# A change to a kernel

A Trainium2 kernel in Tile. Each change is traced through the code before it is run; then its result is given, and at the end why.

## The inputs

From the reference program:

~~~python
D_MODEL = 1024
BATCH = 1
SEQ = 128
DEPTH = 2
DEC_BATCH = 1
DEC_SEQ = 512
PAST_LEN = 128
GRID_W = 64
ROPE_BASE = 10000.0
EPS = 1e-6
Q_BLOCK = 128
H_A = 4
DK_A = 64
DV_A = 128
GATE_RANK = 16
GATE_TAU = 16.0
CHUNK = 64
W_A = H_A * DV_A
H_B = 8
Q_RANK = 384
KV_RANK = 256
NOPE_B = 64
ROPE_B = 32
V_B = 64
QK_B = NOPE_B + ROPE_B
W_B = H_B * V_B
H_C = 4
D_C = 64
W_C = H_C * 2 * D_C
D_FF = 4 * D_MODEL
N_BRANCH = 3
IN_WIDTHS = (H_A * DK_A, H_A * DK_A, W_A, W_A, 2 * GATE_RANK, Q_RANK, KV_RANK, ROPE_B, H_C * 2 * D_C, H_C * 2 * D_C, W_C, N_BRANCH * D_MODEL)
IN_COLS = sum(IN_WIDTHS)
kernel_name = 'hybrid_gla_mla_diff_prefix_dit_step'
~~~

The reference program's inputs, by name, type and shape:

~~~text
x_prompt: float32 [1, 128, 1024]
x_sample: float32 [1, 512, 1024]
state_gla: float32 [1, 2, 2, 4, 64, 128]
cache_mla_ckv: float32 [1, 2, 128, 256]
cache_mla_krope: float32 [1, 2, 128, 32]
cache_diff_k: float32 [1, 2, 128, 4, 2, 64]
cache_diff_v: float32 [1, 2, 128, 4, 128]
c: float32 [1, 1024]
c_ctx: float32 [1024]
w_mod: float32 [2, 1024, 6144]
b_mod: float32 [2, 6144]
g_norm1: float32 [2, 1024]
g_norm2: float32 [2, 1024]
w_in: float32 [2, 1024, 6848]
w_gla_a2: float32 [2, 2, 16, 256]
b_gla_a: float32 [2, 2, 256]
g_gla_out: float32 [2, 128]
g_mla_qa: float32 [2, 384]
g_mla_kva: float32 [2, 256]
w_mla_uq: float32 [2, 384, 768]
w_mla_uk: float32 [2, 256, 512]
w_mla_uv: float32 [2, 256, 512]
g_mla_q: float32 [2, 96]
g_mla_k: float32 [2, 96]
g_diff_q: float32 [2, 64]
g_diff_k: float32 [2, 64]
lam_qk: float32 [2, 4, 64]
g_diff_sub: float32 [2, 128]
w_o_gla: float32 [2, 512, 1024]
w_o_mla: float32 [2, 512, 1024]
w_o_diff: float32 [2, 512, 1024]
w_out: float32 [2, 1024, 1024]
w_mlp1: float32 [2, 1024, 4096]
w_mlp2: float32 [2, 4096, 1024]
~~~

## The kernel

This version passes the check below. Parts that the changes do not touch are left out, as marked.

~~~python
import math
from contextlib import ExitStack, contextmanager
import numpy as np
import concourse.bacc as bacc
import concourse.bass as bass
import concourse.tile as tile
from concourse import mybir
from concourse.bass_utils import run_bass_kernel_spmd
F32 = mybir.dt.float32
F32R = mybir.dt.float32r
I32 = mybir.dt.int32
U8 = mybir.dt.uint8
# ... lines 13 to 18 left out
DEPTH = 2
NL = 512
NP = 128
T = NL + NP
EPS = 1e-6
GRID_W = 64
HALVES = ((0, 256), (256, 640))
# ... lines 26 to 32 stand in the diff
    "rowb": ("tab", 1), "tabmq": ("tab", 1), "tabmk": ("tab", 1), "lampr": ("tab", 1),
    "krn": ("tab", 1), "aan": ("tab", 1), "krg": ("tab", 1), "krc": ("tab", 1), "sskr": ("tab", 1),
# ... lines 35 to 39 left out
    "gla_q": ("gla", 1), "gla_k": ("gla", 1), "gla_es": ("gla", 1), "gla_p": ("gla", 10), "gla_v": ("gla", 5),
# ... lines 41 to 47 stand in the diff
    "tabdq": ("dif", 1), "tabdk": ("dif", 1), "df_q": ("dif", 5), "df_k": ("dfr", 5), "df_v": ("dif", 10),
    "df_sq": ("dif", 1), "df_q0": ("dif", 2), "df_q1": ("dif", 2), "df_k0": ("dif", 2), "df_k1": ("dif", 2), "df_kl": ("dif", 2),
# ... lines 50 to 56 stand in the diff
class Net:
    def __init__(self, nc, tc, a):
        self.nc, self.tc, self.a = nc, tc, a
    def S(self, shape, dt, name):
        pool, bufs = TAGS[name] if name in TAGS else ("small", 2)
        return self.pools[pool].tile(list(shape), dt, name=name, tag=name, bufs=bufs)
    def P(self, shape, name):
        if name not in PSB[self.psn]:
            name = "g"
        return self.ps.tile(list(shape), F32, name=name, tag=name, bufs=PSB[self.psn][name])
    def load_w(self, src, shape):
        nc = self.nc
        c = "wx"[self.turn % 2] if "w2" in self.open else "w"
        self.turn += 1
        raw = self.S(shape, F32, c + "raw")
        nc.sync.dma_start(raw, src)
# ... lines 73 to 79 stand in the diff
        mm = self.nc.tensor.matmul
        mm(out, wh, xh, start=first, stop=False)
        mm(out, wh, xl, start=False, stop=False)
        mm(out, wl, xh, start=False, stop=last)
    def gemm(self, out, ws, hs, c0, c1):
        n = len(hs)
        for k in range(n):
            (wh, wl), (xh, xl) = ws[k], hs[k]
            self.mm3(out, wh, wl, xh[:, c0:c1], xl[:, c0:c1], k == 0, k == n - 1)
# ... lines 89 to 100 left out
        for _ in range(3):
# ... lines 102 to 107 left out
        nc.vector.tensor_tensor(lo, src, hi.bitcast(F32), op=ALU.subtract)
    def fill(self, n):
        while n > 0 and self.fillq:
            if next(self.fillq[0], self) is self:
                self.fillq.pop(0)
            else:
                n -= 1
    @staticmethod
    def drain(g):
        for _ in g:
            pass
# ... lines 119 to 143 left out
    def cond(self):
# ... lines 145 to 147 left out
        th = self.S([128, 16], F32, "cth")
        nc.scalar.activation(th, self.csil, AF.Tanh, scale=0.5)
        nc.vector.scalar_tensor_tensor(self.csil, th, 1.0, self.csil, op0=ALU.add, op1=ALU.mult)
        nc.vector.tensor_scalar(self.csil, self.csil, 0.5, None, op0=ALU.mult)
    def cond_rows(self):
        nc = self.nc
        cb = self.S([128, 2, 1024], F32, "condb")
        for s in range(2):
            for q in range(2):
                p = self.P([128, 512], "g")
                for j in range(4):
                    c = self.csil[:, s * 8 + q * 4 + j:][:, 0:1]
                    nc.tensor.matmul(p[:, j * 128:j * 128 + 128], c.to_broadcast([128, 128]), self.ident)
                nc.scalar.copy(cb[:, s, q * 512:q * 512 + 512], p)
        self.condb = cb
    def mod_tile(self, l, i, buf="modw"):
        nc = self.nc
        w = self.S([128, 1024], F32, buf)
        nc.sync.dma_start(w, self.a["wmod"][l, i])
        for s in range(2):
            junk = self.S([128, 1024], mybir.dt.bfloat16, "mjunk")
            nc.vector.tensor_tensor_reduce(
                out=junk, in0=w, in1=self.condb[:, s], scale=1.0, scalar=0.0,
                op0=ALU.mult, op1=ALU.add, accum_out=self.modv[l][:, i, s:s + 1])
        if i % 4 == 3:
            self.mod_fin(l, i - 3, 4)
    def mod_first(self, b, kind):
        nc = self.nc
        p = self.P([128, 512], "g")
        for j in range(2):
            w = self.S([128, 4, 512], F32, "mraw")
            nc.sync.dma_start(w, self.a["wmods"][kind, b, j])
            for k in range(4):
                nc.tensor.matmul(p[0:2], self.csil[:, j * 4 + k::8], w[:, k], start=(j + k == 0), stop=(j + k == 4))
        row = self.S([2, 512], F32, "mrow")
        nc.scalar.copy(row, p[0:2])
        p = self.P([128, 4, 2], "g")
        for i in range(4):
            nc.tensor.transpose(p[:, i], row[:, i * 128:i * 128 + 128], self.ident[0:2, 0:2])
        i0 = kind * 8 + b * 4
        nc.vector.tensor_copy(self.modv[0][:, i0:i0 + 4], p)
        self.mod_fin(0, i0, 4)
    def mod_fin(self, l, i0, n):
        nc = self.nc
        kind = i0 // 8
# ... lines 193 to 196 left out
        if kind in (1, 4):
# ... lines 198 to 203 left out
    def mod_some(self, n):
        for _ in range(n):
            if self.pending:
                self.mod_tile(*self.pending.pop(0))
    def stat_begin(self):
        self.sq = self.S([128, T], F32, "sqacc")
# ... lines 210 to 226 left out
    def norm_scale(self, half):
# ... lines 228 to 231 left out
        st = bc[:, 384:384 + nt]
# ... lines 233 to 271 left out
    def rope_tables(self, which):
        nc = self.nc
        for nm, g0, n, o in which:
            cs = self.S([128, 4, 2, n], F32, f"tab{nm}")
# ... lines 276 to 286 left out
    def rotate(self, out, x, tab, tt, grp, n, eng):
        cs = self.tab[tab]
        q = n // 4
        t1 = self.S([128, grp, n], F32, f"rt1_{n}")
        t2 = self.S([128, grp, n], F32, f"rt2_{n}")
        eng.tensor_tensor(t1, x, cs[:, tt, 0].unsqueeze(1).to_broadcast([128, grp, n]), op=ALU.mult)
        for b in range(2):
            for hf in range(2):
                i0 = hf * 2 * q + (1 - b) * q
                o0 = hf * 2 * q + b * q
                eng.tensor_tensor(
                    t2[:, :, o0:o0 + q], x[:, :, i0:i0 + q],
                    cs[:, tt, 1, o0:o0 + q].unsqueeze(1).to_broadcast([128, grp, q]), op=ALU.mult)
        eng.tensor_tensor(out, t1, t2, op=ALU.add)
# ... lines 301 to 307 left out
        for tt in range(5):
# ... lines 309 to 315 left out
    def proj_nat(self, l, idx, h, outs, tag=("g", "f")):
        nc = self.nc
        w = [self.load_w(self.a["wn"][l, idx, j], [128, 4, 256]) for j in range(2)]
        ws = [(w[k // 4][0][:, k % 4], w[k // 4][1][:, k % 4]) for k in range(8)]
        for tt in range(5):
            p = self.P([128, 512], tag[tt % len(tag)])
            self.gemm_nat(p[:, :256], ws, h, tt * 128)
            nc.scalar.copy(outs[tt], p[:, :256])
            yield
    def gla_gates(self, l):
# ... lines 326 to 330 left out
        for tt in range(5):
            pt = self.P([128, 512], "gt")
# ... lines 333 to 338 left out
            nc.vector.scalar_tensor_tensor(e[:, tt], m[tt], 2.0, z, op0=ALU.mult, op1=ALU.subtract)
            nc.scalar.activation(e[:, tt], e[:, tt], AF.Exp)
        nc.scalar.activation(e, e, AF.Ln, bias=1.0)
        for tt in range(5):
            nc.vector.tensor_tensor(m[tt], m[tt], e[:, tt], op=ALU.subtract)
        self.g = m
    def gla_qk(self, l, h):
# ... lines 346 to 348 left out
        for hd in range(4):
# ... lines 350 to 356 stand in the diff
                    nc.scalar.mul(self.qd[r:r + 64, hd, c0:c1], p[0:64, :n], 0.125)
                    nc.vector.tensor_copy(self.kd[r:r + 64, hd, c0:c1], p[64:128, :n])
    def gla_r(self, l, h, js):
        nc = self.nc
        for j in js:
            w = self.load_w(self.a["wfm"][l, 4 + j], [128, 8, 128])
# ... lines 363 to 387 left out
    def gla_state(self, l):
        nc = self.nc
        st = self.S([128, 4, 4, 128], F32, "gla_es")
        st = [st[:, c] for c in range(4)]
# ... lines 392 to 416 left out
        for i in range(3):
            for r, c, n in ((0, i, i + 1), (64, 3 - i, 2 - i)):
                for hd in range(4):
                    nc.vector.scalar_tensor_tensor(
                        st[n][r:r + 64, hd], st[c][r:r + 64, hd], et[r:r + 64, c, hd:hd + 1],
                        ds[c][r:r + 64, hd], op0=ALU.mult, op1=ALU.add)
        self.st = st
    def gla_chunk(self, l, c):
        nc = self.nc
        cs = slice(c * 128, c * 128 + 128)
        pi, pf = self.PI[c], self.PF[c]
        q, k = self.qd[:, :, cs], self.kd[:, :, cs]
# ... lines 429 to 431 left out
        for li, h in enumerate(LEVELS + (1,)):
            n = 64 // h
# ... lines 434 to 442 stand in the diff
            k5, q5 = lv(kt, h), lv(qt, h)
            ki, qi = lv(k, h), lv(q, h)
            for r, u in ((0, 1), (64, 0)):
                rs = slice(r, r + 64)
                nc.vector.tensor_tensor(q5[rs, :, :, u], qi[rs, :, :, u], d5[rs, :, :, u], op=ALU.mult)
                if h == 1:
                    nc.scalar.mul(q5[rs, :, :, 1 - u], qi[rs, :, :, 1 - u], 2.0)
                    nc.gpsimd.memset(k5[rs, :, :, u], 0.0)
                    nc.vector.tensor_copy(k5[rs, :, :, 1 - u], ki[rs, :, :, 1 - u])
            if h > 1:
                nc.vector.tensor_tensor(kt, k, dt, op=ALU.mult)
            p = self.P([128, 4, 128], "go")
# ... lines 455 to 468 left out
        for hd in range(4):
# ... lines 470 to 472 left out
        sq = self.S([128, 4, 128], F32, "gla_o")
# ... lines 474 to 481 left out
        for hd in range(4):
            nc.tensor.transpose(p[:, hd], on[:, hd], self.ident)
        y = self.S([128, 4, 128], F32, "ya")
        nc.sync.dma_start(y, self.yr[:, :, cs])
        nc.vector.scalar_tensor_tensor(y, p, self.ghalf, y, op0=ALU.mult, op1=ALU.mult)
        nc.sync.dma_start(self.yd[0][:, :, cs], y)
    def gla_chunks(self, l):
        self.qz = {}
        for h in LEVELS:
# ... lines 491 to 494 left out
            nc.gpsimd.memset(zv[64:128, :, :, 1], 0.0)
# ... lines 496 to 502 stand in the diff
        gens = [self.proj_tail(l, h), self.proj_nat(l, 2, h, self.kvn),
                self.proj_nat(l, 3, h, [q[:, 0:256] for q in self.qdn])]
        for g in gens:
            for _ in range(2):
                next(g)
        for g in gens:
            self.drain(g)
    def mla_latent(self, l):
        nc = self.nc
        ss = self.S([128, 3, 5], F32, "mla_ss")
        for tt in range(5):
# ... lines 514 to 522 left out
        for tt in range(5):
# ... lines 524 to 528 left out
        for i in range(5):
# ... lines 530 to 533 left out
            hi = self.S([128, n], F32R, "latq" if isq else "latk")
# ... lines 535 to 538 left out
            pv = p.rearrange("p a b -> p (a b)")
# ... lines 540 to 553 left out
            else:
                self.ckvT.append((hi, lo))
# ... lines 556 to 560 left out
        nc.scalar.activation(j[:, :32], krc, AF.Square, accum_out=self.sskr[:, 4:5])
        gk = self.row[:, 160:192]
        for tt in range(4):
            self.rotate(self.krg[:, tt:tt + 1], self.krn[:, tt:tt + 1], "mk", tt, 1, 32, nc.gpsimd)
        nc.gpsimd.tensor_tensor(self.krg[:, 4], krc, gk, op=ALU.mult)
        nc.gpsimd.tensor_tensor(self.krg[:, 5], self.krn[:, 4], gk, op=ALU.mult)
    def mla_keys(self, l, grp):
# ... lines 568 to 575 stand in the diff
        rk = self.S([128, 6, 4], F32, "mla_rk")
        rq = self.S([128, 5, 4], F32, "mla_rq")
        self.up[grp] = (qn, kn, rq)
        for kt in range(6):
            p = self.P([128, 512], "g")
            self.gemm_nat(p[:, 0:256], wks, self.ckvT, kt * 128)
# ... lines 582 to 591 stand in the diff
            yield
        self.rsqrt(rk.rearrange("p a b -> p (a b)"), ssk.rearrange("p a b -> p (a b)"), 1.0 / 96, 24)
        for kt in range(6):
# ... lines 595 to 597 left out
                rk[:, kt].unsqueeze(2).to_broadcast([128, 4, 64]), op=ALU.mult)
# ... lines 599 to 617 stand in the diff
                    self.row[:, 128:160].unsqueeze(1).to_broadcast([128, 4, 32]), op=ALU.mult)
            qn.append(q)
            yield
        self.rsqrt(rq.rearrange("p a b -> p (a b)"), ssq.rearrange("p a b -> p (a b)"), 1.0 / 96, 20)
        nc.vector.tensor_scalar(rq, rq, 96.0 ** -0.5, None, op0=ALU.mult)
    def mla_values(self, l, grp):
        nc = self.nc
        w = self.load_w(self.a["wuv"][l, grp], [128, 2, 256])
# ... lines 626 to 636 left out
    def softmax(self, sc, rq, out, tag):
        nc = self.nc
        nm = self.S([128, 1], F32, f"sm_m")
        ax = AX.XY if len(sc.shape) == 3 else AX.X
        nc.vector.tensor_reduce(out=nm, in_=sc, axis=ax, op=ALU.max, negate=True)
        b = self.S([128, 1], F32, f"sm_b")
        nc.vector.tensor_tensor(b, nm, rq, op=ALU.mult)
        s = self.S([128, 1], F32, f"sm_s{tag}")
        nc.scalar.activation(out, sc, AF.Exp, bias=b, scale=rq, accum_out=s)
        return s
    def mla_stack(self, grp, hd):
        nc, gqk = self.nc, self.gqk
        qn, kn, rq = self.up[grp]
        p = self.P([128, 512], "t")
        for tt in range(4):
            nc.tensor.transpose(p[0:96, tt * 128:tt * 128 + 128], qn[tt][:, hd], self.ident)
        qh = self.S([96, T], F32R, "mla_qh")
        ql = self.S([96, T], F32R, "mla_ql")
# ... lines 655 to 658 left out
        for tt in range(4):
            nc.tensor.transpose(p[0:96, tt * 128:tt * 128 + 128], kn[tt][:, hd], self.ident)
        kh = self.S([96, T + 128], F32R, "mla_kh")
        kl = self.S([96, T + 128], F32R, "mla_kl")
# ... lines 663 to 672 left out
        return qh, ql, kh, kl
    def mla_scores(self, grp, hd, qp, stk):
        nc = self.nc
        qh, ql, kh, kl = stk
        rq = self.up[grp][2]
        pts = []
        for qt in (2 * qp, 2 * qp + 1):
            cs = slice(qt * 128, qt * 128 + 128)
            sc = self.P([128, 2, 512], "sc")
            for j in range(2):
                ks = slice(j * 320, j * 320 + 320)
                self.mm3(sc[:, j, 0:320], qh[:, cs], ql[:, cs], kh[:, ks], kl[:, ks], True, True)
            pt = self.S([128, T], F32, "pt")
# ... lines 686 to 698 stand in the diff
            pts.append(pt)
        return pts
    def mla_values_dot(self, hd, qp, pts, pv):
        nc = self.nc
        e, pr = hd % 2, hd // 2
        o = pv[:, qp * 256:qp * 256 + 256]
        for k0 in (0, 2, 4):
# ... lines 706 to 712 left out
            th = self.S([128, 512], F32R, "mla_th")
            tl = self.S([128, 512], F32R, "mla_tl")
            n = nk * 256
            nc.scalar.copy(th[:, :n], p[:, :n])
            nc.vector.tensor_tensor(tl[:, :n], p[:, :n], th[:, :n].bitcast(F32), op=ALU.subtract)
            for i in range(nk):
                kt = k0 + i
                vw = self.vv[kt][:, pr, 2 * e:2 * e + 2].rearrange("p a b -> p (a b)")
                nc.tensor.matmul(o, vw, th[:, i * 256:i * 256 + 256], start=(kt == 0), stop=False)
                nc.tensor.matmul(o, vw, tl[:, i * 256:i * 256 + 256], start=False, stop=(kt == 4))
    def mla_prompt(self, grp, hd, stk, pp):
# ... lines 724 to 731 stand in the diff
    def mla_prompt_dot(self, pr, pp, yb, o):
        nc = self.nc
        p = self.P([128, 512], "t")
        for e in range(2):
            nc.tensor.transpose(p[:, e * 128:e * 128 + 128], pp[:, e], self.ident)
        th = self.S([128, 512], F32R, "mla_th")
        tl = self.S([128, 512], F32R, "mla_tl")
        nc.scalar.copy(th[:, 0:256], p[:, 0:256])
        nc.vector.tensor_tensor(tl[:, 0:256], p[:, 0:256], th[:, 0:256].bitcast(F32), op=ALU.subtract)
# ... lines 741 to 752 stand in the diff
                yb[main:main + 64, 512:640], pv[main:main + 64, cs], tmp[main:main + 64], op=ALU.add)
        nc.sync.dma_start(self.yd[1][:, o], yb)
    def mla_attend(self, l):
        nc = self.nc
        steps = [(g, hd, qp) for g in range(2) for hd in range(4) for qp in range(2)]
        stk = {(0, 0): self.mla_stack(0, 0)}
        pts = {0: self.mla_scores(0, 0, 0, stk[0, 0])}
        ups, later = self.mla_keys(l, 1), None
        for i, (g, hd, qp) in enumerate(steps):
            if qp == 0 and i + 2 < len(steps):
                n = steps[i + 2][:2]
                if n == (1, 0):
                    self.drain(ups)
                stk[n] = self.mla_stack(*n)
            if i + 1 < len(steps):
                n = steps[i + 1]
                pts[i + 1] = self.mla_scores(*n, stk[n[:2]])
            if hd % 2 == 0 and qp == 0:
                yb = self.S([128, T], F32, "yb")
                pp = self.S([128, 2, 128], F32, "mla_pp")
            if qp == 0:
                pv = self.P([128, 512], "y")
                self.mla_prompt(g, hd, stk[g, hd], pp[:, hd % 2])
            self.mla_values_dot(hd, qp, pts.pop(i), pv)
# ... lines 777 to 787 stand in the diff
                nc.scalar.copy(tmp[main:main + 64], pv[oth:oth + 64])
                nc.vector.tensor_tensor(
                    yb[main:main + 64, 0:512], pv[main:main + 64], tmp[main:main + 64], op=ALU.add)
                if hd % 2:
                    later = (hd // 2, pp, yb, g * 2 + hd // 2)
# ... lines 793 to 797 left out
    def diff_proj(self, l, ch, i, h):
        r = [self.S([128, 256], F32, f"df_{'qkv'[i]}") for t in range(5)]
        self.raw[ch, i] = r
        return self.proj_nat(l, 4 + ch * 3 + i, h, r, ("f",) if ch else ("g", "f"))
    def diff_prep(self, l, ch, i):
        nc = self.nc
        x = self.raw[ch, i]
        tab, g0 = (("dq", 0), ("dk", 64))[i]
        ss = self.S([128, 5, 4], F32, "df_ss")
# ... lines 807 to 816 stand in the diff
        for tt in range(5):
            x4 = x[tt].rearrange("p (a b) -> p a b", a=4)
            if tt < 4:
                self.rotate(x4, x4, tab, tt, 4, 64, nc.vector if i == 0 else nc.gpsimd)
            else:
                nc.vector.tensor_tensor(
                    x4, x4, self.row[:, g0:g0 + 64].unsqueeze(1).to_broadcast([128, 4, 64]), op=ALU.mult)
            if i == 1:
                nc.vector.tensor_tensor(
                    x4, x4, r[:, tt].unsqueeze(2).to_broadcast([128, 4, 64]), op=ALU.mult)
        if i == 1:
            nc.sync.dma_start(self.a["o_dk"][l, :, ch * 256:ch * 256 + 256], x[4])
            return
        rq = self.S([128, 5, 4], F32, "df_rq")
        nc.vector.tensor_scalar(rq, r, 0.125, None, op0=ALU.mult)
        self.rqd[ch] = rq
    def diff_heads(self, q, k, hd, kc):
# ... lines 834 to 836 left out
        kl = self.S([128, T + 128], F32R, "df_kl")
        cs = slice(hd * 128, hd * 128 + 128)
        def put_q(p, o, n):
            for c in range(2):
                hi, lo, dst = slice(c * 64, c * 64 + 64), slice(64 - c * 64, 128 - c * 64), qs[c][:, o:o + n]
                nc.scalar.copy(dst[hi], p[hi])
                nc.vector.tensor_tensor(dst[lo], p[hi], dst[hi].bitcast(F32), op=ALU.subtract)
        def put_k(p, o, n):
# ... lines 845 to 851 stand in the diff
            for tt in range(4):
                nc.tensor.transpose(p[:, tt * 128:tt * 128 + 128], x[tt][:, cs], self.ident)
            put(p, 0, 512)
        p = self.P([128, 512], "t")
        nc.tensor.transpose(p[:, 0:128], q[4][:, cs], self.ident)
        nc.tensor.transpose(p[:, 128:256], k[4][:, cs], self.ident)
# ... lines 858 to 860 left out
        return qs, ks, kl
    def diff_product(self, out, stk, c, cs, kk):
        qs, ks, kl = stk
        rs = slice(c * 64, c * 64 + 64)
        self.nc.tensor.matmul(out, qs[c][:, cs], ks[c][:, kk], start=True, stop=False)
        self.nc.tensor.matmul(out, qs[c][rs, cs], kl[rs, kk], start=False, stop=True)
    def diff_scores(self, hd, qp, stk, rq, s0):
        As = []
        for qt in (2 * qp, 2 * qp + 1):
            cs = slice(qt * 128, qt * 128 + 128)
            ps_, ss_ = [], []
            for c in range(2):
                sc = self.P([128, 2, 512], "sc")
                for j in range(2):
                    self.diff_product(sc[:, j, 0:320], stk, c, cs, slice(j * 320, j * 320 + 320))
                pt = self.S([128, T], F32, f"pd{c}")
# ... lines 877 to 882 left out
    def diff_dot(self, hd, qp, As, vs, py):
# ... lines 884 to 886 left out
        for k0 in (0, 2, 4):
# ... lines 888 to 895 left out
            nc.scalar.copy(at[:, :nk * 256], p[:, :nk * 256])
# ... lines 897 to 901 left out
    def diff_prompt(self, hd, stk, rq, s0):
        nc = self.nc
# ... lines 904 to 912 stand in the diff
        nc.tensor.transpose(p[:, 0:128], pps[0], self.ident)
        at = self.S([128, 128], F32, "df_atp")
        nc.scalar.copy(at, p[:, 0:128])
# ... lines 916 to 922 left out
    def diff_attend(self, l, h):
        nc = self.nc
        steps = [(ch, hd, qp) for ch in range(2) for hd in range(2) for qp in range(2)]
        kcs, vcs, stk, s0, pts = {}, {}, {}, {}, {}
# ... lines 927 to 944 left out
        for i, (ch, hd, qp) in enumerate(steps):
# ... lines 946 to 953 left out
            v = self.raw[ch, 2]
            if hd == 0 and qp == 0:
                s_p = self.S([128, 2], F32, "df_sp")
                yc = [self.S([128, T], F32, "yc") for _ in range(2)]
                ats = []
            if qp == 0:
                py = self.P([128, 4, 128], "y")
                ats.append(self.diff_prompt(hd, stk[ch, hd], self.rqd[ch], s_p[:, hd:hd + 1]))
            self.diff_dot(hd, qp, pts.pop(i), v[0:4] + [vcs[ch]], py)
# ... lines 963 to 969 stand in the diff
            if qp == 1:
                later.append(self.diff_out(l, py, s0[ch, hd], 4, [yc[hd]]))
            if hd == 1 and qp == 1:
                yp = self.P([128, 2, 128], "t")
                for e in range(2):
# ... lines 975 to 982 stand in the diff
        nc = self.nc
        nc.vector.tensor_copy(s0, ss_[0])
        rt = self.S([128, 1], F32, "df_rt")
        nc.vector.reciprocal(rt, ss_[1])
        nc.vector.tensor_scalar(rt, rt, ss_[0], self.nlam, op0=ALU.mult, op1=ALU.mult)
        nc.vector.scalar_tensor_tensor(p0, p1, rt, p0, op0=ALU.mult, op1=ALU.add)
    def diff_out(self, l, py, s0, n, out):
        nc = self.nc
        yn = self.S([128, 4, 128], F32, "df_yn")
        nc.scalar.copy(yn[:, :n], py)
        r0 = self.S([128, n], F32, f"df_r0{n}")
        nc.vector.reciprocal(r0, s0)
        sq = self.S([128, 4, 128], F32, "df_ysq")
# ... lines 996 to 1049 left out
    def merge(self, l, b, h):
        nc = self.nc
        if b == 0:
            self.ys = {}
            self.drain(self.merge_in(0))
# ... lines 1055 to 1060 left out
        for m in range(8):
# ... lines 1062 to 1067 left out
            wo = self.load_w(self.a["wo"][l, b, m], [128, 4, 128])
            ws = [(wo[0][:, k], wo[1][:, k]) for k in range(4)]
            if b == 2:
                mh = self.S([128, T], F32R, "mh")
                ml = self.S([128, T], F32R, "ml")
                outs.append((mh, ml))
            for i, (c0, c1) in enumerate(HALVES):
# ... lines 1075 to 1078 left out
                if b:
# ... lines 1080 to 1088 stand in the diff
        c0 = HALVES[half][0]
        for p0, p1, s in PARTS[half]:
            self.nc.vector.scalar_tensor_tensor(
                dst[:, p0:p1], p[:, p0 - c0:p1 - c0], self.moda[l][:, kind * 8 + m, s:s + 1], src[:, p0 - o:p1 - o],
                op0=ALU.mult, op1=ALU.add)
    def order(self, head, tail):
        out = [(m, i) for i in range(2) for m in range(head)]
        out += [(m, i) for m in range(head, 8 - tail) for i in range(2)]
        return out + [(m, i) for i in range(2) for m in range(8 - tail, 8)]
    def out_proj(self, l, ms, xsrc):
        self.stat_begin()
# ... lines 1100 to 1107 stand in the diff
                wts[m] = [(w[0][:, k], w[1][:, k]) for k in range(8)]
            c0, c1 = HALVES[i]
            xin = self.S([128, 384], F32, "xin")
            self.nc.sync.dma_start(xin[:, :c1 - c0], xsrc(m)[:, c0:c1])
            p = self.P([128, 512], "g")
            self.gemm(p[:, :c1 - c0], wts[m], ms, c0, c1)
# ... lines 1114 to 1127 stand in the diff
                    hid[i] = (self.S([128, T], F32R, "uh"), self.S([128, T], F32R, "ul"))
                uh, ul = hid[i]
                c0, c1 = HALVES[half]
# ... lines 1131 to 1133 left out
                r = self.S([128, 384], F32, "relu")
                nc.scalar.activation(r[:, :n], p[:, :n], AF.Relu)
# ... lines 1136 to 1149 stand in the diff
                    wts[m] = [(w[0][:, k], w[1][:, k]) for k in range(8)]
# ... lines 1151 to 1154 left out
                if i and j < 3:
                    self.mod_some(1)
                if j == 3 and not last:
                    self.stat_add(xs[m], i)
                if j == 3:
                    dst = self.a["o_x"][:, m] if last else self.xs_dram[:, m]
                    nc.sync.dma_start(dst[:, c0:c1], xs[m][:, c0:c1])
# ... lines 1162 to 1164 left out
    def pool(self, *names, side=None, space=None):
        with ExitStack() as st:
            kw = {} if space is None else {"space": space}
            for n in names:
                p = st.enter_context(self.tc.tile_pool(name=n, bufs=1, side=side, reuse_waits="tile", **kw))
                self.pools[n] = p
                self.open.add(n)
                st.callback(self.open.discard, n)
            yield p
    def psum(self, name):
        st = ExitStack()
        self.ps = st.enter_context(self.pool(name, space=PSUM))
        self.psn = name
# ... lines 1178 to 1184 stand in the diff
            dr = op(tc.tile_pool(name="dr", bufs=1, space=DRAM))
# ... lines 1186 to 1195 left out
            nx.enter_context(self.pool("nrm", "st", "mj"))
# ... lines 1197 to 1218 stand in the diff
            self.consts2()
            for l in range(DEPTH):
                for st in (nx, xp):
                    st.close()
                xp, nx, pm, w2 = self.layer(l, self.h, w2, pm)
            for st in (nx, xp, pm, w2):
                st.close()
    def layer(self, l, h, w2, ps):
# ... lines 1227 to 1234 left out
        self.ftag = "ff"
        self.mid, self.fillq, self.early, self.up, self.raw, self.rqd = False, [], set(), {}, {}, {}
        fl, lat, latT, mla = ExitStack(), ExitStack(), ExitStack(), ExitStack()
# ... lines 1238 to 1240 left out
        self.fillq.append(self.gla_r(l, h, range(4)))
# ... lines 1242 to 1250 stand in the diff
        w2.close()
        mla.enter_context(self.pool("yb", "att", "mla"))
        self.fill(1)
# ... lines 1254 to 1266 stand in the diff
        ps = self.psum("pgla")
        self.gla_gates(l)
# ... lines 1269 to 1283 stand in the diff
        self.drain(self.diff_proj(l, 0, 0, h))
        self.diff_prep(l, 0, 1)
# ... lines 1286 to 1292 stand in the diff
        for g in self.fillq:
            g.close()
        for st in (dif, ps, dfr):
# ... lines 1296 to 1302 stand in the diff
        if l + 1 < DEPTH:
            self.pending += [(l + 1, i) for i in range(48)]
        if self.pending:
            w2.enter_context(self.pool("mj", side="right"))
# ... lines 1307 to 1310 left out
        if self.pending:
            self.cond_rows()
        self.merge(l, 0, h)
        self.merge(l, 1, h)
        mrb.close()
# ... lines 1316 to 1328 stand in the diff
def _rope_tables():
# ... lines 1330 to 1360 left out
def _layout(i):
# ... lines 1362 to 1376 left out
    ch = [w[:, :, 512:768], w[:, :, 768:1024], w[:, :, 1952:2208], w[:, :, 1568:1824]]
# ... lines 1378 to 1380 left out
    ch = np.stack(ch, 1)
# ... lines 1382 to 1415 left out
    st = g["state_gla"][0]
    d["state"] = np.ascontiguousarray(st.transpose(0, 1, 3, 2, 4).reshape(DEPTH, 128, 4, 128))
# ... lines 1418 to 1423 left out
    d["tri"] = np.triu(np.full((128, 128), 1.0 / 16.0, f))
# ... lines 1425 to 1444 stand in the diff
}
def _build(nc, tc, a):
    Net(nc, tc, a).run()
def _unlayout(r):
    x = r["o_x"].transpose(1, 0, 2).reshape(D, T).T
    st = r["o_st"].reshape(DEPTH, 2, 64, 4, 128).transpose(0, 1, 3, 2, 4)[None]
    ckv = r["o_ckv"].transpose(0, 3, 2, 1).reshape(1, DEPTH, 128, 256)
    return (
        np.ascontiguousarray(x[NL:])[None], np.ascontiguousarray(x[:NL])[None], np.ascontiguousarray(st),
# ... lines 1454 to 1467 left out
~~~

## The check

Each version is built for the chip and then run in the instruction-level simulator with its race detector on. The run must end, and the outputs must be finite and agree with the reference within bounds. A version can fail by a data race, a semaphore race, a deadlock, NaN or inf, wrong values, a read of memory that it has not written, or a refusal by the build. The simulator fills memory that was never written with NaN and refuses most reads of bytes that still belong to an earlier tile. Tile gives a tile its slot at its first write; tiles of one tag take their slots in the order in which the code first writes them, while other ready work may be reordered; a deadlock over slots is found when the kernel is built.

## Change 1, to the kernel above

~~~diff
--- before.py
+++ after.py
@@ -26,7 +26,13 @@
 PARTS = (((0, 256, 0),), ((256, 512, 0), (512, 640, 1)))
 LEVELS = (64, 32, 16, 8, 4, 2)
 VEC = 32
-MB = (2, 4)
+MLA_KEYS = (0, 0, 0, 3, 4, 4, 0, 0, 0, 0, 0, 0, 0, 0, 0, 0)
+MLA_FILL = (1, 0, 1, 0, 0, 0, 1, 1, 1, 1, 1, 1, 1, 1, 1, 1)
+DIFF_FILL = (0, 2)
+MERGE_MODS = ((1, 1, 1, 1, 1, 1, 1, 1), (0, 1, 0, 1, 0, 1, 0, 1), (1, 1, 1, 1, 0, 0, 0, 0))
+OUT_MODS = (2, 2, 2, 2, 0, 0, 0, 0)
+MERGE_AHEAD = 3
+SKEW = (3, 6, 3)
 TAGS = {
     "wraw": ("w", 2), "whi": ("w", 3), "wlo": ("w", 3), "xraw": ("w2", 1), "xhi": ("w2", 3), "xlo": ("w2", 3), "hh": ("h", 8), "hl": ("h", 8),
     "sm_m": ("small", 4), "sm_b": ("small", 4), "sm_s0": ("small", 4), "sm_s1": ("small", 4), "sm_r": ("small", 4),
@@ -41,7 +47,7 @@
     "wa2": ("gla", 1), "aT": ("gla", 2), "gla_t0": ("gla", 2), "gla_t1": ("gla", 2),
     "gla_t2": ("gla", 2), "gla_A": ("gla", 2), "gla_o": ("gla", 2),
     **{f"gla_z{h}": ("gla", 1) for h in LEVELS},
-    "mla_sq": ("mla", 1), "mla_v": ("mla", 6), "mla_kn": ("mla", 6), "mla_qn": ("mla", 5),
+    "mla_sq": ("mla", 1), "mla_v": ("mla", 6), "mla_kn": ("mla", 9), "mla_qn": ("mla", 5),
     "mla_pp": ("mla", 2), "mla_qh": ("mla", 2), "mla_ql": ("mla", 2), "mla_kh": ("mla", 2), "mla_kl": ("mla", 2),
     "pt": ("att", 4), "mla_th": ("mla", 2), "mla_tl": ("mla", 2), "mla_tmp": ("mla", 1), "mla_tmp2": ("mla", 1),
     "rt1_32": ("tab", 1), "rt2_32": ("tab", 1), "rt1_64": ("dif", 1), "rt2_64": ("dif", 1),
@@ -50,7 +56,7 @@
     "df_kc": ("dif", 2), "df_vc": ("dif", 2), "df_at": ("dif", 3), "df_pp0": ("dif", 1), "df_pp1": ("dif", 1),
     "df_atp": ("dif", 2), "df_ysq": ("dif", 1), "df_yn": ("dif", 2),
     "yin": ("mrg", 2), "yh": ("mrg", 4), "oyh": ("mrb", 4), "oyl": ("mrb", 4), "yl": ("mrg", 4), "th": ("mrg", 2), "mh": ("mo", 8), "ml": ("mo", 8),
-    "xin": ("xin", 3), "mjunk": ("mj", 1), "condb": ("mj", 1), "modw": ("mj", 1), "mraw": ("st", MB[0]), "sraw": ("st", MB[1]), "maskf": ("st", 2), "mrow": ("st", 2), "uh": ("mlp", 8), "ul": ("mlp", 8), "relu": ("mlp", 3),
+    "xin": ("xin", 3), "mjunk": ("mj", 1), "condb": ("mj", 1), "modw": ("mj", 1), "mraw": ("st", 2), "sraw": ("st", 4), "maskf": ("st", 2), "mrow": ("st", 2), "uh": ("mlp", 8), "ul": ("mlp", 8), "relu": ("mlp", 3),
 }
 PSB = {"pn": {"g": 6, "n": 2}, "pgla": {"g": 2, "go": 4, "gt": 2}, "patt": {"g": 2, "f": 1, "sc": 2, "y": 1}}
 ROW = 448
@@ -73,7 +79,7 @@
         hi = self.S(shape, F32R, c + "hi")
         lo = self.S(shape, F32R, c + "lo")
         nc.scalar.copy(hi, raw)
-        eng = nc.gpsimd if WP[self.phase][self.turn % 2] else nc.vector
+        eng = nc.gpsimd if self.pool_lo else nc.vector
         eng.tensor_tensor(lo, raw, hi.bitcast(F32), op=ALU.subtract)
         return hi, lo
     def mm3(self, out, wh, wl, xh, xl, first, last):
@@ -350,7 +356,7 @@
             w = self.load_w(self.a["wfm"][l, hd], [128, 8, 128])
             ws = [(w[0][:, k], w[1][:, k]) for k in range(8)]
             for c0, c1 in HALVES:
-                p = self.P([128, 512], QT[hd % 2])
+                p = self.P([128, 512], ("g", "go")[hd % 2])
                 n = c1 - c0
                 self.gemm(p[:, :n], ws, h, c0, c1)
                 for r in (0, 64):
@@ -434,9 +440,8 @@
             dt = self.S([128, 4, 128], F32, "gla_t0")
             mid = lv(pi, h)[:, :, :, 0, h - 1:h].to_broadcast([128, 4, n, h])
             d5, f5 = lv(dt, h), lv(pf, h)
-            for hd in range(1):
-                nc.gpsimd.tensor_tensor(d5[:, :, :, 1], f5[:, :, :, 1], mid, op=ALU.subtract)
-                nc.gpsimd.tensor_tensor(d5[:, :, :, 0], mid, f5[:, :, :, 0], op=ALU.subtract)
+            nc.gpsimd.tensor_tensor(d5[:, :, :, 1], f5[:, :, :, 1], mid, op=ALU.subtract)
+            nc.gpsimd.tensor_tensor(d5[:, :, :, 0], mid, f5[:, :, :, 0], op=ALU.subtract)
             nc.scalar.activation(dt, dt, AF.Exp)
             kt = self.S([128, 4, 128], F32, "gla_t1")
             qt = self.qz[h] if h > 1 else self.S([128, 4, 128], F32, "gla_t2")
@@ -496,7 +501,7 @@
             self.qz[h] = z
         for c in range(5):
             self.gla_chunk(l, c)
-            self.fill(FG)
+            self.fill(3)
     def mla_down(self, l, h):
         self.qdn = [self.S([128, 384], F32, "qdn") for t in range(5)]
         self.kvn = [self.S([128, 256], F32, "kvn") for t in range(5)]
@@ -568,8 +573,6 @@
         nc = self.nc
         wk = self.load_w(self.a["wuk"][l, grp], [128, 2, 256])
         wks = [(wk[0][:, k], wk[1][:, k]) for k in range(2)]
-        wq = [self.load_w(self.a["wuq"][l, grp, :, a:b], [128, b - a, 384]) for a, b in ((0, 2), (2, 3))]
-        wqs = [(wq[k // 2][0][:, k % 2], wq[k // 2][1][:, k % 2]) for k in range(3)]
         qn, kn = [], []
         ssq = self.S([128, 5, 4], F32, "mla_ssq")
         ssk = self.S([128, 6, 4], F32, "mla_ssk")
@@ -582,10 +585,7 @@
             k = self.S([128, 4, 96], F32, "mla_kn")
             nc.scalar.copy(k[:, :, 0:64], p[:, 0:256].rearrange("p (a b) -> p a b", a=4))
             sq = self.S([128, 4, 96], F32, "mla_sq")
-            if OA:
-                nc.scalar.activation(sq[:, :, 0:64], p[:, 0:256].rearrange("p (a b) -> p a b", a=4), AF.Square)
-            else:
-                nc.gpsimd.tensor_tensor(sq[:, :, 0:64], k[:, :, 0:64], k[:, :, 0:64], op=ALU.mult)
+            nc.scalar.activation(sq[:, :, 0:64], p[:, 0:256].rearrange("p (a b) -> p a b", a=4), AF.Square)
             nc.vector.tensor_reduce(out=ssk[:, kt], in_=sq[:, :, 0:64], axis=AX.X, op=ALU.add)
             nc.vector.tensor_scalar(ssk[:, kt], ssk[:, kt], self.sskr[:, kt:kt + 1], None, op0=ALU.add)
             kn.append(k)
@@ -599,19 +599,18 @@
             nc.gpsimd.tensor_tensor(
                 k[:, :, 64:96], self.krg[:, kt:kt + 1].to_broadcast([128, 4, 32]),
                 rk[:, kt].unsqueeze(2).to_broadcast([128, 4, 32]), op=ALU.mult)
+        wq = [self.load_w(self.a["wuq"][l, grp, :, a:b], [128, b - a, 384]) for a, b in ((0, 2), (2, 3))]
+        wqs = [(wq[k // 2][0][:, k % 2], wq[k // 2][1][:, k % 2]) for k in range(3)]
         for tt in range(5):
             p = self.P([128, 512], "g")
             self.gemm_nat(p[:, :384], wqs, self.qdT, tt * 128)
             q = self.S([128, 4, 96], F32, "mla_qn")
             nc.scalar.copy(q.rearrange("p a b -> p (a b)"), p[:, :384])
             sq = self.S([128, 4, 96], F32, "mla_sq")
-            if OA:
-                nc.scalar.activation(sq.rearrange("p a b -> p (a b)"), p[:, :384], AF.Square)
-            else:
-                nc.gpsimd.tensor_tensor(sq, q, q, op=ALU.mult)
+            nc.scalar.activation(sq.rearrange("p a b -> p (a b)"), p[:, :384], AF.Square)
             nc.vector.tensor_reduce(out=ssq[:, tt], in_=sq, axis=AX.X, op=ALU.add)
             if tt < 4:
-                self.rotate(q[:, :, 64:96], q[:, :, 64:96], "mq", tt, 4, 32, nc.gpsimd if OR else nc.vector)
+                self.rotate(q[:, :, 64:96], q[:, :, 64:96], "mq", tt, 4, 32, nc.vector)
             else:
                 nc.vector.tensor_tensor(
                     q[:, :, 64:96], q[:, :, 64:96],
@@ -686,13 +685,7 @@
             s = self.softmax(sc[:, :, 0:320], rq[:, qt, hd:hd + 1], pt.rearrange("p (a b) -> p a b", a=2), 0)
             rs = self.S([128, 1], F32, "sm_r")
             nc.vector.reciprocal(rs, s)
-            if OB == 1 and qt % 2:
-                nc.scalar.mul(pt, pt, rs)
-            elif OB == 2 and qt % 2:
-                nc.vector.tensor_scalar(pt, pt, rs, None, op0=ALU.mult)
-            elif OB == 3:
-                (nc.scalar.mul(pt, pt, rs) if qt % 2 else nc.vector.tensor_scalar(pt, pt, rs, None, op0=ALU.mult))
-            elif OB == 4:
+            if qt % 2:
                 nc.scalar.mul(pt, pt, rs)
             else:
                 nc.gpsimd.tensor_scalar(pt, pt, rs, None, op0=ALU.mult)
@@ -724,8 +717,8 @@
         nc = self.nc
         qh, ql, kh, kl = stk
         sc = self.P([128, 512], "t")
-        self.mm3(sc[:, 0:PW], qh[:, 512:640], ql[:, 512:640], kh[:, 768 - PW:768], kl[:, 768 - PW:768], True, True)
-        s = self.softmax(sc[:, PW - 128:PW], self.up[grp][2][:, 4, hd:hd + 1], pp, 0)
+        self.mm3(sc[:, 0:256], qh[:, 512:640], ql[:, 512:640], kh[:, 512:768], kl[:, 512:768], True, True)
+        s = self.softmax(sc[:, 128:256], self.up[grp][2][:, 4, hd:hd + 1], pp, 0)
         rs = self.S([128, 1], F32, "sm_r")
         nc.vector.reciprocal(rs, s)
         nc.vector.tensor_scalar(pp, pp, rs, None, op0=ALU.mult)
@@ -741,12 +734,12 @@
         pv = self.P([128, 512], "t")
         for e in range(2):
             vw = self.vv[5][:, pr, 2 * e:2 * e + 2].rearrange("p a b -> p (a b)")
-            ps = slice(e * 256, e * 256 + PV)
-            nc.tensor.matmul(pv[:, ps], vw, th[:, e * (256 - PV):e * (256 - PV) + PV], start=True, stop=False)
-            nc.tensor.matmul(pv[:, ps], vw, tl[:, e * (256 - PV):e * (256 - PV) + PV], start=False, stop=True)
+            ps = slice(e * 256, e * 256 + 256)
+            nc.tensor.matmul(pv[:, ps], vw, th[:, 0:256], start=True, stop=False)
+            nc.tensor.matmul(pv[:, ps], vw, tl[:, 0:256], start=False, stop=True)
         for e in range(2):
             main, oth = (0, 64) if e == 0 else (64, 0)
-            cs = slice(e * (128 + PV), e * (128 + PV) + 128)
+            cs = slice(e * 384, e * 384 + 128)
             tmp = self.S([128, 128], F32, "mla_tmp2")
             nc.scalar.copy(tmp[main:main + 64], pv[oth:oth + 64, cs])
             nc.vector.tensor_tensor(
@@ -777,11 +770,9 @@
             if later:
                 self.mla_prompt_dot(*later)
                 later = None
-            n = UR[i] if i < 8 else 0
-            for _ in range(n):
+            for _ in range(MLA_KEYS[i]):
                 next(ups, None)
-            if not n:
-                self.fill(FM[i % 2])
+            self.fill(MLA_FILL[i])
             if qp == 1:
                 main, oth = (0, 64) if hd % 2 == 0 else (64, 0)
                 tmp = self.S([128, 512], F32, "mla_tmp")
@@ -807,10 +798,7 @@
         for tt in range(5):
             sq = self.S([128, 4, 64], F32, "df_sq")
             x4 = x[tt].rearrange("p (a b) -> p a b", a=4)
-            if OD:
-                nc.scalar.activation(sq, x4, AF.Square)
-            else:
-                nc.gpsimd.tensor_tensor(sq, x4, x4, op=ALU.mult)
+            nc.scalar.activation(sq, x4, AF.Square)
             nc.vector.tensor_reduce(out=ss[:, tt], in_=sq, axis=AX.X, op=ALU.add)
         r = self.S([128, 5, 4], F32, "df_r")
         self.rsqrt(r.rearrange("p b c -> p (b c)"), ss.rearrange("p b c -> p (b c)"), 1.0 / 64, 20)
@@ -845,7 +833,7 @@
             for c in range(2):
                 hi, oth, dst = slice(c * 64, c * 64 + 64), slice(64 - c * 64, 128 - c * 64), ks[c][:, o:o + n]
                 nc.scalar.copy(dst[hi], p[hi])
-                (nc.scalar.copy if KE[c] else nc.vector.tensor_copy)(dst[oth], p[hi])
+                nc.scalar.copy(dst[oth], p[hi])
                 nc.vector.tensor_tensor(kl[hi, o:o + n], p[hi], dst[hi].bitcast(F32), op=ALU.subtract)
         for x, put in ((q, put_q), (k, put_k)):
             p = self.P([128, 512], "t")
@@ -904,9 +892,9 @@
         pps, ss_ = [], []
         for c in range(2):
             sc = self.P([128, 512], "t")
-            self.diff_product(sc[:, 0:PW], stk, c, slice(512, 640), slice(768 - PW, 768))
+            self.diff_product(sc[:, 0:256], stk, c, slice(512, 640), slice(512, 768))
             pt = self.S([128, 128], F32, f"df_pp{c}")
-            ss_.append(self.softmax(sc[:, PW - 128:PW], rq[:, 4, hd * 2 + c:hd * 2 + c + 1], pt, c))
+            ss_.append(self.softmax(sc[:, 128:256], rq[:, 4, hd * 2 + c:hd * 2 + c + 1], pt, c))
             pps.append(pt)
         self.diff_mix(pps[0], pps[1], ss_, s0)
         p = self.P([128, 512], "t")
@@ -963,7 +951,7 @@
             if ch == 0:
                 for _ in range(5):
                     next(nxt, None)
-            self.fill(FD[ch])
+            self.fill(DIFF_FILL[ch])
             for f in later:
                 f()
             later = []
@@ -975,8 +963,8 @@
                     nc.tensor.matmul(yp[:, e], ats[e], v[4][:, e * 128:e * 128 + 128])
                 later.append(self.diff_out(l, yp, s_p, 2, yc))
                 later.append(lambda ch=ch, yc=yc: store(ch, yc))
-        self.ftag = FT
-        self.fill(FE)
+        self.ftag = "fg"
+        self.fill(1)
         for f in later:
             f()
     def diff_mix(self, p0, p1, ss_, s0):
@@ -1080,9 +1068,9 @@
                     nc.gpsimd.tensor_tensor(mg[m][:, c0:c1], mg[m][:, c0:c1], t[:, c0:c1], op=ALU.add)
                 if b == 2:
                     self.split(mg[m][:, c0:c1], n, mh[:, c0:c1], ml[:, c0:c1])
-            if m >= MG:
+            if m >= MERGE_AHEAD:
                 next(nxt, None)
-            self.mod_some(int(ML[b][m]))
+            self.mod_some(MERGE_MODS[b][m])
         self.drain(nxt)
         return outs
     def add_res(self, l, kind, m, half, p, src, dst, o=0):
@@ -1100,8 +1088,8 @@
         xs = [self.S([128, T], F32, "x") for k in range(8)]
         wts = {}
         self.norm_begin()
-        for m, i in self.order(0, SK[0]):
-            if (m, i) == (8 - SK[0], 1):
+        for m, i in self.order(0, SKEW[0]):
+            if (m, i) == (8 - SKEW[0], 1):
                 self.norm(l, 1, xs, 0)
             if m not in wts:
                 w = self.load_w(self.a["wout"][l, m], [128, 8, 128])
@@ -1114,14 +1102,14 @@
             self.add_res(l, 2, m, i, p, xin, xs[m], c0)
             self.stat_add(xs[m], i)
             if i and l == 0:
-                self.mod_some(int(ML[3][m]))
+                self.mod_some(OUT_MODS[m])
         self.norm(l, 1, xs, 1)
         return xs
     def mlp(self, l, xs, h, last):
         nc = self.nc
         for j in range(4):
             hid, wts = [None] * 8, {}
-            for i, half in self.order(SK[1] if j == 0 else 0, 0):
+            for i, half in self.order(SKEW[1] if j == 0 else 0, 0):
                 if i not in wts:
                     w = self.load_w(self.a["w1"][l, j * 8 + i], [128, 8, 128])
                     wts[i] = [(w[0][:, k], w[1][:, k]) for k in range(8)]
@@ -1136,14 +1124,14 @@
                 nc.scalar.activation(uh[:, c0:c1], r[:, :n], AF.Square)
                 nc.gpsimd.tensor_tensor(r[:, :n], r[:, :n], r[:, :n], op=ALU.mult)
                 nc.vector.tensor_tensor(ul[:, c0:c1], r[:, :n], uh[:, c0:c1].bitcast(F32), op=ALU.subtract)
-                if half and (j or i >= MI):
-                    self.mod_some(1 if j else MJ)
+                if half and (j or i):
+                    self.mod_some(1)
             wts = {}
             if j == 3 and not last:
                 self.stat_begin()
                 self.norm_begin()
-            for m, i in self.order(0, SK[2] if j == 3 and not last else 0):
-                if j == 3 and not last and (m, i) == (8 - SK[2], 1):
+            for m, i in self.order(0, SKEW[2] if j == 3 and not last else 0):
+                if j == 3 and not last and (m, i) == (8 - SKEW[2], 1):
                     self.norm(l + 1, 0, xs, 0)
                 if m not in wts:
                     w = self.load_w(self.a["w2"][l, j, m], [128, 8, 128])
@@ -1178,7 +1166,7 @@
         return st
     def run(self):
         nc, tc, a = self.nc, self.tc, self.a
-        self.pools, self.open, self.turn, self.phase = {}, set(), 0, 0
+        self.pools, self.open, self.turn, self.pool_lo = {}, set(), 0, True
         with ExitStack() as top:
             op = top.enter_context
             self.cst = op(tc.tile_pool(name="cst", bufs=1))
@@ -1197,22 +1185,19 @@
             pm = self.psum("pn")
             xs = [self.S([128, T], F32, "x") for k in range(8)]
             self.stat_begin()
-            for b, kind in SO[0]:
-                self.mod_first(b, kind)
+            self.mod_first(0, 1)
             for k in range(8):
                 nc.sync.dma_start(xs[k], a["x"][:, k])
                 for i in range(2):
                     self.stat_add(xs[k], i)
-            if SO[1]:
-                self.cond_rows()
-            for b in SO[1]:
-                for i in range(4):
-                    self.mod_tile(0, b * 4 + i, "sraw")
+            self.cond_rows()
+            for i in range(4):
+                self.mod_tile(0, i, "sraw")
             self.norm_begin()
             for half in range(2):
                 self.norm_scale(half)
-            for b, kind in SO[2]:
-                self.mod_first(b, kind)
+            self.mod_first(1, 1)
+            self.mod_first(1, 0)
             for k in (0, 4):
                 for half in range(2):
                     self.norm_apply(0, 0, xs, half, range(k, k + 4))
@@ -1242,9 +1227,9 @@
         self.fillq.append(self.gates_early(l, 0, h, range(8)))
         self.fillq.append(self.gates_early(l, 1, h, range(8)))
         self.fillq.append(self.gates_early(l, 2, h, range(8)))
-        self.phase = 0
+        self.pool_lo = True
         self.mla_down(l, h)
-        self.phase = 1
+        self.pool_lo = False
         self.fill(4)
         self.mla_latent(l)
         lat.close()
@@ -1254,13 +1239,12 @@
         self.drain(self.mla_keys(l, 0))
         self.fill(1)
         self.mla_values(l, 0)
-        self.fill(2)
+        self.fill(1)
         ps.close()
         ps = self.psum("patt")
         self.mla_attend(l)
         for st in (mla, latT, ps):
             st.close()
-        self.phase = 2
         dfr, gla, dif = ExitStack(), ExitStack(), ExitStack()
         dfr.enter_context(self.pool("dfr", side="right"))
         gla.enter_context(self.pool("gla"))
@@ -1269,15 +1253,14 @@
         self.gla_qk(l, h)
         self.v = [self.S([128, 512], F32, "gla_v") for t in range(5)]
         for i in range(2):
-            self.drain(self.proj_nat(l, i, h, [v[:, i * 256:i * 256 + 256] for v in self.v], VT))
+            self.drain(self.proj_nat(l, i, h, [v[:, i * 256:i * 256 + 256] for v in self.v], ("g", "go")))
         self.gla_prefix(l)
         self.gla_state(l)
-        self.fill(2)
+        self.fill(3)
         self.gla_chunks(l)
         self.drain(self.diff_proj(l, 0, 1, h))
         for st in (gla, ps):
             st.close()
-        self.phase = 3
         dif.enter_context(self.pool("dif"))
         ps = self.psum("patt")
         self.rope_tables((("dq", 0, 64, 0), ("dk", 64, 64, 0)))
@@ -1286,7 +1269,7 @@
         self.diff_prep(l, 0, 0)
         self.drain(self.diff_proj(l, 0, 2, h))
         nc.sync.dma_start(self.a["o_dv"][l, :, 0:256], self.raw[0, 2][4])
-        self.fill(2)
+        self.fill(3)
         self.diff_attend(l, h)
         while self.mid:
             self.fill(1)
@@ -1296,7 +1279,6 @@
             st.close()
         fl.close()
         pm = self.psum("pn")
-        self.phase = 4
         w2 = ExitStack()
         xp, mo, nrm, xin, mrg, mrb = (ExitStack() for _ in range(6))
         self.pending = [(l, i) for i in range(16, 48)] if l == 0 else []
@@ -1316,13 +1298,11 @@
         mo.enter_context(self.pool("mo"))
         ms = self.merge(l, 2, h)
         mrg.close()
-        self.phase = 5
         w2.enter_context(self.pool("w2", side="right"))
         xin.enter_context(self.pool("xin"))
         xs = self.out_proj(l, ms, (lambda m: a["x"][:, m]) if l == 0 else (lambda m: self.xs_dram[:, m]))
         xin.close()
         mo.close()
-        self.phase = 6
         with self.pool("mlp"):
             self.mlp(l, xs, self.h, l + 1 == DEPTH)
         return xp, nrm, pm, w2
@@ -1425,20 +1405,6 @@
     d["mask"] = _level_masks()
     d["rope"] = _rope_tables()
     return d
-OA, OB, PW, PV = 1, 1, 256, 256
-MI, MJ = 0, 1
-MG = 4
-SO = (((0, 1),), (0,), ((1, 1), (1, 0)))
-OD = 1
-UR = (0, 0, 0, 0, 6, 5, 1, 0)
-OR = 0
-KE = (1, 1)
-QT, VT, FT = ("g", "go"), ("g", "go"), "fg"
-FM, FG, FD, FE = (1, 1), 3, (0, 2), 1
-ML = ("11111111", "01010101", "11110000", "22220000")
-WP = ((1, 1), (0, 0), (0, 0), (0, 0), (0, 0), (0, 0), (0, 0))
-SK = (4, 6, 4)
-TCKW = {}
 _OUTS = {
     "o_x": (128, 8, T), "o_st": (DEPTH, 128, 4, 128), "o_ckv": (DEPTH, 128, 2, 128),
     "o_kr": (DEPTH, 128, 32), "o_dk": (DEPTH, 128, 512), "o_dv": (DEPTH, 128, 512),
~~~

### Trace

**Step 1. Hunks in order.**
- Constants: tuning names become `MLA_KEYS`, `MLA_FILL`, `DIFF_FILL`, `MERGE_MODS`, `OUT_MODS`, `MERGE_AHEAD = 3` (was `MG = 4`), `SKEW = (3, 6, 3)` (was `SK = (4, 6, 4)`).
- Tags: `mla_kn` 6 to 9; `mraw` and `sraw` keep 2 and 4.
- `load_w`: `WP[phase]` becomes `pool_lo`.
- `gla_qk`, `gla_chunk`: literals; a one-trip loop goes.
- `gla_chunks`: `fill(3)`, as `FG`.
- `mla_keys`: the `wuq` load moves after the key part; squares and rotate have fixed engines.
- `mla_scores`, `mla_prompt`, `mla_prompt_dot`: `OB`, `PW`, `PV` folded.
- `mla_attend`: new key and fill schedule.
- `diff_*`: `OD`, `KE`, `PW`, `FD`, `FT`, `FE` folded.
- `merge`: `nxt` starts at m = 3.
- `out_proj`, `mlp`: skew 3; the mod condition becomes `half and (j or i)`.
- `run`, `layer`: mod setup unrolled; `pool_lo` set; fill counts 2 to 1 or 3.
- Removed globals, `TCKW` among them.

**Step 2. Folded constants.** `PW = 256` gives 768 - 256 = 512, and `sc[:, 128:256]`: same slices. `PV = 256` gives `th[:, 0:256]` and `cs` at e*384: same. `OB = 1` leaves odd `qt` on ScalarE and the rest on GpSimd. `KE = (1, 1)` was already two ScalarE copies. `WP` is (1, 1) only in phase 0, which spans the time up to the end of `mla_down`; layer 1 resets it, as `self.pool_lo = True` does. GpSimd touches no PSUM here: its squares read p through `nc.scalar.activation`. These edits change nothing.

**Step 3. `SO` unrolled.** `((0, 1),)`, `(0,)`, `((1, 1), (1, 0))` become `mod_first(0, 1)`, tiles 0..3, `mod_first(1, 1)`, `mod_first(1, 0)`. Tiles covered: 8..11, 0..3, 12..15, 4..7. All sixteen are there.

**Step 4. Does starting group 1 keys at i = 3 exhaust `mla_kn`?** Group 0 holds six tiles, last read in `mla_stack(0, 3)`, written in the code at i = 4 (`steps[6]`). At i = 3 three `next` calls run kt = 0, 1, 2 into the three extra slots. At i = 4 the stack comes first, then kt = 3, 4, 5 and q tile 0. Group 0's five `mla_qn` tiles are released by that same stack. At i = 5 come q tiles 1..4, and `self.drain(ups)` at i = 6 finishes `rq` before `mla_stack(1, 0)`. The nine buffers suffice. The growth is 3 × 1536 = 4608 bytes per partition; the pool total cannot be formed from the printed lines.

**Step 5. Weight slots.** `whi` and `wlo` have three slots. `wk` is last used at kt = 5, before the `wuq` loads in code order, so peak demand falls from three to two in the moved form. Even a fill generator stopped with a live weight leaves room: that weight, then `wk`'s freed slot, then the third. No slot cycle follows.

**Step 6. Fill totals.** Before `gla_chunks` the old count is 4+1+1+2+13+2 = 23; the new is 4+1+1+1+12+3 = 22. `gla_r` is first in the queue with four weights, so it should be through before `self.yr` is read. Its body is left out, so its yield count is not visible.

**Step 7. Skew 3.** `order(0, 3)` yields m = 0..4 in pairs, then (5,0), (6,0), (7,0), (5,1), (6,1), (7,1). The norm of half 0 fires at (5, 1), after every half-0 `stat_add`. Three weights live at once instead of four; `w` and `w2` together hold six.

**Step 8. `MERGE_AHEAD`.** `nxt` merely begins one m earlier. Old code already ran it while `ys[b]` was being read at m = 4..7, and it passed. The body is left out.

**Step 9. Is every modulation tile still computed?** In layer 0 `pending` is tiles 16..47 of layer 0, 32 entries, plus `[(l + 1, i) for i in range(48)]`: 80 entries. Only `mod_some` pops them.
- `merge`: 8 + 4 + 4 = 16, tiles 16..31.
- `out_proj`: 2 at each of m = 0..3, 8 pops, tiles 32..39, all before the norm at (5, 1), which needs shift and scale.
- `mlp`, old: `MI = 0`, so every `half` = 1 trip pops: 8 in each of four j. The second loop pops 8 for j = 0, 1, 2. That is 32 + 24 = 56. Total 16 + 8 + 56 = 80, exactly all.
- `mlp`, new: `if half and (j or i)` skips j = 0, i = 0. That loop gives 7, so 55, total 79.

**Step 10. First consequence, layer 0.** After the j = 0 first loop tiles 40..46 are done and 47 is not. In the second loop `(0, 1)` pops 47, and `mod_fin(0, 44, 4)` runs before m = 4. Layer 0's gates are ready in time.

**Step 11. Second consequence, layer 1.** One entry, (1, 47), remains at the end of layer 0. Does anything pop it later? In layer 1 the printed line `self.pending = [(l, i) for i in range(16, 48)] if l == 0 else []` drops it. Three unseen lines end `mlp`; they have to hold the half-1 norm for the next layer and the decorator of `pool`. The unseen start of `layer` could flush in principle, but the old count left nothing to flush there.

**Step 12. Effect.** `mod_tile` calls `mod_fin` only at `i % 4 == 3`. With i = 47 lost, `mod_fin(1, 44, 4)` never runs, so `moda[1]` columns 44..47 are never filled. These are kind 5, m = 4..7: by the index `kind * 8 + m` in `add_res`, the gate of layer 1's second residual. A scalar read from never-written SBUF is NaN in the simulator, and `scalar_tensor_tensor` multiplies and adds it into `xs`, which goes to `o_x`. This is independent of schedule.

**Step 13. Rest.** `TCKW` is deleted with no printed use; an unseen use would stop the build, but none is shown.

**Step 14. Weighing.** The certain fault on the printed lines is the lost 80th tile: layer 1's last four gate columns hold unwritten memory. Slots, skew and folding hold. The expected sign is NaN in the layer-1 residual; classing it as an unwritten read is the next likeliest name for the same event.

Verdict before the run: it produces NaN or inf (chance of passing: 12 in 100).

### Result

The version read memory that it had not written, or went out of bounds.

~~~text
RuntimeError: Attempt to read data for sbuf tensor moda1_91 (id: 13) accessed memory that's uninitialized
~~~

## Trying a fix

Steps 9, 11 and 12 of the trace already found this. The message's `moda1_91` is layer 1's `moda[1]`, left partly unwritten because `if half and (j or i):` drops one of 80 pops. The repair tried here restores that pop; the message gives no column.

~~~diff
--- before.py
+++ after.py
@@ -1125,5 +1125,5 @@
                 nc.gpsimd.tensor_tensor(r[:, :n], r[:, :n], r[:, :n], op=ALU.mult)
                 nc.vector.tensor_tensor(ul[:, c0:c1], r[:, :n], uh[:, c0:c1].bitcast(F32), op=ALU.subtract)
-                if half and (j or i):
+                if half:
                     self.mod_some(1)
             wts = {}
~~~

The first `mlp` loop pops 8 tiles for each j again, so 16 + 8 + 32 + 24 = 80 empties `pending`, and `mod_fin(1, 44, 4)` runs. The extra `modw` use stands where the earlier version had it. The build got through, so `mla_kn` at nine fits. A race or wrong values in the last part of layer 1, or from one fill fewer, could still show, but the remaining edits traced clean. Chance of passing: 93 in 100.

The patched version passed the check.

The run confirms that the restored call cures the fault; the patched version was not run on a chip. It adds no order and gives up nothing of the change but the skipped trip. The forecast's "the remaining edits traced clean" is too strong: steps 6 and 8 left the bodies of `gla_r` and `merge_in` open, and the pass tested all hunks together.

## Why change 1 failed

`mod_some` takes entries only where it is called, so within `layer` the pops asked for must come to at least the queue's length before the next layer replaces the list with `[]`. The old guard `i >= MI` with `MI = 0` was always true and kept the count at 80; with `j` at 0, a bare `i` is false at the first trip. On a chip (not run) the code alone shows harm: layer 1's last gates would be whatever SBUF held.

The trace in hindsight. Step 9 decided it, and its count of 79 pops against 80 entries is correct. Step 14 is false in "The expected sign is NaN in the layer-1 residual": the simulator refused the read itself, the unwritten read that the step ranked second. Step 12 is false for the same reason where it has the scalar carried into `xs` and `o_x`: the memory does hold NaN, but the run stopped at the read, so no NaN from it reached an output. Step 11 guessed at the unseen end of `mlp` and start of `layer`; the result settles that nothing there computes the lost tile. Steps 6 and 8 rested on left-out bodies of `gla_r` and `merge_in`, and step 13 on unseen uses of `TCKW`. The patched version passes with the `mla_kn` growth, the fill totals, the skew and the deleted global unchanged, so the simulator finds no fault in them.

To carry over. Where a change folds a tuning constant into a condition that guards a work-queue pop, recount all pops against the queue's length: here `i >= MI` with `MI = 0` was always true, while a bare `i` drops the first trip.
